# A change to a kernel

A Trainium2 kernel in Tile. Each change is traced through the code before it is run; then its result is given, and at the end why.

## The inputs

From the reference program:

~~~python
D_MODEL = 1024
BATCH = 1
SEQ = 1024
DEPTH = 2
N_MIXERS = 2
RMS_EPS = 1e-6
ROPE_THETA = 10000.0
Q_BLOCK = 128
MAX_POS_OFFSET = 4096
DA_HEADS = 8
DA_QK_DIM = 64
DA_V_DIM = 2 * DA_QK_DIM
DA_WIDTH = DA_HEADS * DA_V_DIM
MLA_HEADS = 8
MLA_Q_LORA = 384
MLA_KV_LORA = 256
MLA_NOPE = 128
MLA_ROPE = 64
MLA_V = 128
MLA_WIDTH = MLA_HEADS * MLA_V
MLA_IN = MLA_Q_LORA + MLA_KV_LORA + MLA_ROPE + MLA_WIDTH
kernel_name = "hybrid_diffattn_mla_adaln_encoder"
_drawn_inputs = setup_inputs
def setup_inputs(seed: int = 0) -> dict:
    key = jax.random.key(seed)
    ks = jax.random.split(key, 24)
    f32 = jnp.float32
    nrm = lambda k, shape, fan_in: jax.random.normal(k, shape, f32) * (fan_in ** -0.5)
    gain = lambda k, n: 1.0 + 0.02 * jax.random.normal(k, (n,), f32)
    D = D_MODEL
    x = jax.random.normal(ks[0], (BATCH, SEQ, D), f32)
    c = jax.random.normal(ks[1], (BATCH, D), f32)
    offs = jax.random.randint(ks[2], (BATCH, 1), 0, MAX_POS_OFFSET, dtype=jnp.int32)
    positions = offs + jnp.arange(SEQ, dtype=jnp.int32)[None, :]
    return {
        "x": x,
        "c": c,
        "positions": positions,
        "ada_w0": nrm(ks[3], (D, 3 * D), D),
        "ada_b0": 0.02 * jax.random.normal(ks[4], (3 * D,), f32),
        "norm_g0": gain(ks[5], D),
        "w_in0": nrm(ks[6], (D, 4 * DA_WIDTH), D),
        "lam_q1": 0.1 * jax.random.normal(ks[7], (DA_QK_DIM,), f32),
        "lam_k1": 0.1 * jax.random.normal(ks[8], (DA_QK_DIM,), f32),
        "lam_q2": 0.1 * jax.random.normal(ks[9], (DA_QK_DIM,), f32),
        "lam_k2": 0.1 * jax.random.normal(ks[10], (DA_QK_DIM,), f32),
        "subln_g": gain(ks[11], DA_V_DIM),
        "w_out0": nrm(ks[12], (DA_WIDTH, D), DA_WIDTH),
        "ada_w1": nrm(ks[13], (D, 3 * D), D),
        "ada_b1": 0.02 * jax.random.normal(ks[14], (3 * D,), f32),
        "norm_g1": gain(ks[15], D),
        "w_in1": nrm(ks[16], (D, MLA_IN), D),
        "q_a_norm_g": gain(ks[17], MLA_Q_LORA),
        "w_q_b": nrm(ks[18], (MLA_Q_LORA, MLA_HEADS * (MLA_NOPE + MLA_ROPE)), MLA_Q_LORA),
        "kv_a_norm_g": gain(ks[19], MLA_KV_LORA),
        "w_kv_b": nrm(ks[20], (MLA_KV_LORA, MLA_HEADS * (MLA_NOPE + MLA_V)), MLA_KV_LORA),
        "w_out1": nrm(ks[21], (MLA_WIDTH, D), MLA_WIDTH),
        "final_norm_g": gain(ks[22], D),
    }
def setup_inputs(seed=0):
    import zlib
    import numpy as np
    out = dict(_drawn_inputs(seed))
    spreads = {}
    factors = {'ada_b0': 2.765,
     'norm_g0': 6.017,
     'lam_q1': 200.0,
     'lam_k1': 64.0,
     'lam_q2': 8.0,
     'lam_k2': 8.0,
     'subln_g': 6.983,
     'ada_b1': 4.924,
     'norm_g1': 8.0,
     'q_a_norm_g': 8.0,
     'kv_a_norm_g': 8.0,
     'final_norm_g': 19.962}
    for name, (base, spread) in spreads.items():
        noise = np.random.default_rng([zlib.crc32(name.encode()), seed]).standard_normal(out[name].shape)
        drawn = base * np.exp(spread * noise) if base else spread * noise
        out[name] = __import__('jax').numpy.asarray(drawn.astype(out[name].dtype))
    for name, factor in factors.items():
        out[name] = (out[name] * factor).astype(out[name].dtype)
    return out
~~~

## The kernel

This version passes the check below. Parts that the changes do not touch are left out, as marked.

~~~python
import math
from contextlib import ExitStack, nullcontext
import numpy as np
import concourse.bass as bass
import concourse.tile as tile
from concourse import mybir
from concourse._compat import with_exitstack
from concourse.masks import make_identity
F32 = mybir.dt.float32
F32R = mybir.dt.float32r
I32 = mybir.dt.int32
BF16 = mybir.dt.bfloat16
# ... lines 13 to 15 left out
PSUM = bass.MemoryType.PSUM
DRAM = bass.MemoryType.DRAM
P = 128
D = 1024
T = 1024
NT = T // P
KT = D // P
HF = 512
NH = 8
# ... lines 25 to 29 left out
VEC, NVEC = {}, 0
# ... lines 31 to 35 left out
DEF1 = 0
FILL0 = ((1, 2, 1, 1, 1, 0), (1, 1, 1, 1, 1, 1)) * 3 + ((1, 2, 1, 1, 1, 0), (1, 1, 1, 1, 1, 0))
FILL1 = ((1, 0, 1, 0), (0, 1, 0, 0)) * 4
SPL1 = 2
Z_PRE = 16
# ... lines 41 to 55 stand in the diff
G1_AT = 7
VB = (3, 3)
WV1 = 3
ADA_B = 4
X1_AT = 6
HL_V = (0, 1)
# ... lines 62 to 67 stand in the diff
SKEW = 1
PADL = 96 // 4
PADR = 96 // 4
GUARD = 2.0 ** 40
# ... lines 72 to 75 left out
def f32v(ap):
    return ap.bitcast(F32)
@with_exitstack
def trunk(ctx: ExitStack, tc: tile.TileContext, A, out):
    nc = tc.nc
    SP, PE, V, S, G = nc.sync, nc.tensor, nc.vector, nc.scalar, nc.gpsimd
    def pool(stack, name, bufs=1, side="left", space=None):
        kw = dict(name=name, bufs=bufs, reuse_waits="tile")
        if space is not None:
            kw["space"] = space
            if space == DRAM:
                kw.pop("reuse_waits")
        else:
            kw["side"] = side
        return stack.enter_context(tc.tile_pool(**kw))
# ... lines 91 to 95 left out
    ps = None
    NB = {}
    psa = pool(ctx, "psacc", bufs=1, space=PSUM)
    turn = 0
    def psum(name, **tags):
        nonlocal ps, turn
        pst.close()
        NB.clear()
        NB.update(tags)
        turn = 0
        ps = pool(pst, name, bufs=1, space=PSUM)
    def bank(tag, name, shape=None):
        nonlocal turn
        if tag == "acc":
            turn += 1
            if (turn - 1) % (2 + NB.get("accx", 0)) < 2:
                return psa.tile([P, HF], F32, name=name, tag="acc", bufs=2)
            tag = "accx"
        return ps.tile(shape or [P, HF], F32, name=name, tag=tag, bufs=NB[tag])
    dr = pool(ctx, "dr", bufs=1, space=DRAM)
    padr = pool(ctx, "padr", side="right")
# ... lines 117 to 123 stand in the diff
    ident = const.tile([P, P], F32, name="ident")
    make_identity(nc, ident)
    ones = const.tile([P, P], F32, name="ones")
    V.memset(ones, 1.0)
# ... lines 128 to 131 left out
    def part(name):
        lo, n = VEC[name]
        return vec[:, lo : lo + n]
    mods = []
    for l in range(2):
        a_ = const.tile([P, KT], F32, name=f"moda{l}")
        b_ = const.tile([P, KT], F32, name=f"modb{l}")
        mods.append((part(f"norm_g{l}"), part(f"ada_bsh{l}"), part(f"ada_bsc{l}"), a_, b_))
    g8 = const.tile([P, 1], F32, name="g8")
    V.tensor_scalar(g8, part("subln_g"), 0.5 * (1.0 - LAM0) * math.sqrt(P) / GUARD, None, op0=ALU.mult)
    qag, kvg, inv = part("q_a_norm_g"), part("kv_a_norm_g"), part("inv")
# ... lines 143 to 145 left out
    def rsqrt(w, n):
        y = sm.tile([P, n], F32, name="rq_y")
        G.tensor_tensor(out=y, in0=w, in1=mhalf[:, :n], op=ALU.pow)
        return y
    def rsqrt8k(w):
        y, u = sm.tile([P, 1], F32, name="rq_y"), sm.tile([P, 1], F32, name="rq_t")
        V.tensor_scalar(y.bitcast(I32), w.bitcast(I32), -0.5, float(0x5F3759DF), op0=ALU.mult, op1=ALU.add)
        for c in (3.0, 12.0, 768.0):
# ... lines 154 to 163 stand in the diff
    def in_turn(ins):
        return tc.keep_in_program_order(ins) if mk else ins
    def load_strip(srcs, nks, wp=None, pair_of=None):
        return split_strip(fetch_strip(srcs, nks), wp, pair_of)
    def fetch_strip(srcs, nks):
        raws = []
        for src, nk in zip(srcs, nks):
            raw = wst.tile([P, HF], F32, name="wraw", tag="wraw", bufs=2)
            fetch_strip.last = SP.dma_start(raw[:, : nk * P], src).ins
            raws.append((raw, nk))
        return raws
    def split_strip(raws, wp=None, pair_of=None):
        hi, lo = [], []
        for raw, nk in raws:
            h_, l_ = split_raw(raw, nk, wp, pair_of)
            hi += h_
            lo += l_
        return hi, lo
    def split_raw(raw, nk, wp=None, pair_of=None):
        hi, lo = [], []
# ... lines 184 to 187 left out
            h_ = (wp or wst).tile([P, HF], F32R, name="wh", tag="whl", bufs=4 if wp else 6)
            l_ = (wp or wst).tile([P, HF], F32R, name="wl", tag="whl", bufs=4 if wp else 6)
        with behind("S"):
            cp = S.copy(h_[:, :n], raw[:, :n])
        sub = (V if pair_of else G).tensor_sub(l_[:, :n], raw[:, :n], f32v(h_[:, :n]))
# ... lines 193 to 197 left out
        load_strip.last = cp.ins
        return hi, lo
    def strip_half(w, rhs, half):
        hi, lo = w
        acc = bank("acc", "acc")
# ... lines 203 to 207 left out
    def gen_half(w, rhs, half, consume):
        hi, lo = w
# ... lines 210 to 220 left out
        raws = items[n][0]()
        for i, (_, rhs, consume) in enumerate(items):
# ... lines 223 to 235 left out
        def __init__(self):
            self.q = []
        def add(self, *entries):
            self.q += entries
        def tick(self):
            if self.q:
                t = self.q.pop(0)
                if t:
                    t()
# ... lines 245 to 247 left out
    side = Side()
    class Stream:
        def __init__(self, gen):
            self.gen = gen
            self.count = 0
        def step(self, n):
            for _ in range(n):
                if next(self.gen, self) is self:
                    return
                self.count += 1
                side.tick()
    def rope(rp, acc, half, scale, eng=G):
        cs = slice(half * HF, half * HF + HF)
        raw = rp.tile([P, HF], F32, name="rp_raw", tag="rp", bufs=6)
# ... lines 262 to 294 left out
    def store_v(l, sp, acc, tt, fh, tag="vst", bufs=None):
# ... lines 296 to 304 left out
        vt = []
        for th in range(2):
            t = vp.tile([P, 2, 4, P], F32R, name="vt", tag="vt", bufs=3)
# ... lines 308 to 317 left out
        mk["V"] = V.tensor_sub(ptl[kh][:, :, dst], tr, f32v(pth[kh][:, :, dst])).ins
# ... lines 319 to 325 left out
    def softmax_part(ap_, s_ps, zs, bufs=3):
# ... lines 327 to 339 left out
    def mod_load(src, mp, nb, tag="ada"):
        w = mp.tile([P, D], F32, name="ada", tag=tag, bufs=nb)
        mod_load.last = SP.dma_start(w, src).ins
        return w
    def mod_dot(w, bias, acc, c_):
        return V.tensor_tensor_reduce(out=w, in0=w, in1=c_, scale=0.5, scalar=bias, op0=ALU.mult, op1=ALU.add, accum_out=acc)
    def mod_pair(l, j, ws, c_):
        g, bsh, bsc, a_, b_ = mods[l]
# ... lines 348 to 350 left out
        return V.scalar_tensor_tensor(out=a_[:, js], in0=a_[:, js], scalar=1.0, in1=g[:, js], op0=ALU.add, op1=ALU.mult).ins
    def gen_mods(load, c2):
        g, bsh, bsc, a_, b_ = mods[1]
# ... lines 354 to 362 left out
    def norm_x(ss, xs, on_act=()):
        y = inv_rms(ss, len(xs))
        for j, x_ in enumerate(xs):
# ... lines 366 to 370 left out
    def h_chunk(l, xn4, k, dst, hp, sub=G, wide=False, act=False, f32=None):
        _, _, _, a_, b_ = mods[l]
# ... lines 373 to 380 left out
        hh, hl = dst
# ... lines 382 to 405 left out
        for i, piece in enumerate(x_):
# ... lines 407 to 412 left out
            junk = p1.tile([P, D], BF16, name="junk", tag="junk", bufs=1)
            return S.activation(junk[:, :n], piece, AF.Square, accum_out=dst)
        junk = p1.tile([P, D], BF16, name="junk2", tag="h32", bufs=2)
        return V.tensor_tensor_reduce(out=junk[:, :n], in0=piece, in1=piece, scale=1.0, scalar=0.0, op0=ALU.mult, op1=ALU.add, accum_out=dst)
# ... lines 417 to 422 left out
        raw = p1b.tile([P, HF], F32, name="wvr", tag="wvr", bufs=2)
        SP.dma_start(raw, src)
        return raw
    def load_wv(src, eng=G):
        return split_wv(fetch_wv(src), eng)
    def split_wv(raw, eng=G):
# ... lines 429 to 436 left out
        for _ in range(n):
# ... lines 438 to 465 left out
        V.scalar_tensor_tensor(out=ang, in0=kk, scalar=-C3, in1=ang, op0=ALU.mult, op1=ALU.add)
# ... lines 467 to 473 left out
        fs = slice(f * HF, f * HF + HF)
# ... lines 475 to 569 left out
        k0, (wh, wl) = k - SKEW, wv0[k - SKEW]
        hh, hl = h0[k0][0]
        for tt in range(4):
# ... lines 573 to 575 left out
        PE.matmul(kacc, wk0[0][k0], hh, start=k0 == 0, stop=False)
        PE.matmul(kacc, wk0[1][k0], hh, start=False, stop=False)
        for tt in range(4):
            PE.matmul(vacc[tt], hl[:, tt * P : (tt + 1) * P], wh, start=False, stop=k0 == KT - 1)
        PE.matmul(kacc, wk0[0][k0], hl, start=False, stop=k0 == KT - 1)
# ... lines 581 to 598 left out
    for tt in range(4):
# ... lines 600 to 613 left out
    for tt in range(4):
        store_v(0, p1b, vacc[tt], 4 + tt, 0)
    def v0_tile(tt, fh, wv):
        half, tl = tt // 4, tt % 4
        acc = bank("acc", "vps")
# ... lines 619 to 648 left out
        gz = wst.tile([P, HF], F32, name="gz", tag="gz", bufs=3)
        S.activation(th, acc, AF.Tanh, scale=0.5)
        V.scalar_tensor_tensor(out=gz, in0=th, scalar=1.0, in1=acc, op0=ALU.add, op1=ALU.mult)
# ... lines 652 to 668 left out
    for i, _ in enumerate(gen_half(wk0, h0, 1, lambda acc: k_done(0)(acc, 1))):
# ... lines 670 to 673 left out
    for i, _ in enumerate(gen_half(wq0, h0, 1, lambda acc: q_done(0)(acc, 1))):
# ... lines 675 to 699 left out
    def q_tile(h, half, ti, zz, ep, mid=lambda i: None):
# ... lines 701 to 715 left out
        V.tensor_scalar(z1, z1, z0, neglam[:, 0:1], op0=ALU.mult, op1=ALU.mult)
        combined.append(V.scalar_tensor_tensor(out=e0, in0=e1, scalar=z1[:, 0:1], in1=e0, op0=ALU.mult, op1=ALU.add).ins)
        return e0
    first, combined = [], []
    for tt in range(8):
        if tt == V_LATE:
            psum("ps2", sc=2, tr=1, pv=1)
            zz0 = sm.tile([P, 4], F32, name="zz")
            first += [zz0, q_tile(0, 0, 0, zz0, a0a)]
        for _ in range(MODS[tt]):
            next(mods_g)
# ... lines 727 to 729 left out
    assert next(mods_g, 0) == 0
# ... lines 731 to 734 left out
    def finish(o, y, l, h, half, dst, ap_, dgs):
        if dst is None:
            b, rb = bcast_rows(ap_, y, "osq", 4)
            def scale():
# ... lines 739 to 760 stand in the diff
    def head_out(o_, o, sq):
        S.activation(sq, o_, AF.Square, scale=1.0 / GUARD)
        S.mul(o, o_, g8[:, 0:1])
    def subln(o, sq, zz, half, h, dst):
        if dst is None:
            in_turn(G.tensor_mul(o, o, GZ[h][half]))
        else:
            V.tensor_mul(o, o, GZ[h][half])
        def rest():
            pt = bank("acc" if dst is None else "tr", "ssq")
            for j in range(4):
                PE.matmul(pt[:, j : j + 1], sq[:, j * P : (j + 1) * P], ones[:, 0:1], start=True, stop=True)
            w = sm.tile([P, 4], F32, name="sl_w")
            fin = sm.tile([P, 4], F32, name="sl_f")
            V.tensor_mul(fin, zz, zz)
            V.scalar_tensor_tensor(out=w, in0=fin, scalar=P * EPS / GUARD ** 2, in1=pt[:, 0:4], op0=ALU.mult, op1=ALU.add)
            V.scalar_tensor_tensor(out=fin, in0=fin, scalar=FMAX / GUARD ** 2, in1=w, op0=ALU.mult, op1=ALU.is_ge)
            V.tensor_scalar(w, w, 3.0e38, None, op0=ALU.min)
            y = rsqrt(w, 4)
            in_turn(G.tensor_mul(y, y, fin))
            finish(o, y, 0, h, half, dst, a0b if dst is None else None, sq)
        if dst is None and h < NH - 1:
            hooks.append(rest)
        else:
            rest()
    class Tail:
        def __init__(self, qp, t, e, zz, c):
            self.qp, self.t, self.e, self.zz, self.c = qp, t, e, zz, c
            self.mate = tails[1]
# ... lines 790 to 794 left out
        def pv(self, kh):
# ... lines 796 to 804 left out
            cs = slice((qp % 2) * 256, (qp % 2) * 256 + 256)
# ... lines 806 to 810 left out
        prev, last = tails
# ... lines 812 to 823 left out
        prev, last = tails
# ... lines 825 to 850 left out
                zz = first.pop(0) if first else sm.tile([P, 4], F32, name="zz")
# ... lines 852 to 895 left out
    def load_ot(dst, src):
        for part_, src_ in zip(dst, src):
            SP.dma_start(f32v(part_), src_)
    class OutW:
        def __init__(self, l, pre, npre, nraw):
            self.l, self.pre, self.npre, self.nraw, self.late, self.nlate = l, pre, npre, nraw, None, 0
            self.gb = pre.tile([P, D], F32, name="gb", tag="gb", bufs=1)
            SP.dma_start(self.gb, gateS[l][None, :].to_broadcast([P, D]))
        def fetch(self, f, h):
            raw = self.pre.tile([P, HF], F32, name="wor", tag="wor", bufs=self.nraw)
            SP.dma_start(raw, A[f"w_out{self.l}"][f, h])
            return raw
        def load(self, f, h, spare=False):
            return self.split(self.fetch(f, h), h, spare)
        def split(self, raw, h, spare=False):
            early = h < self.npre
            nb = 2 * self.npre if early else self.nlate
            wpool, tag = (self.pre if early else self.late), "wo"
            if spare:
                wpool, tag, nb = wst, "whl", 6
            hi = wpool.tile([P, HF], F32R, name="woh", tag=tag, bufs=nb)
            lo = wpool.tile([P, HF], F32R, name="wol", tag=tag, bufs=nb)
            with behind("S"):
                S.copy(hi, raw)
            in_turn(G.tensor_sub(lo, raw, f32v(hi)))
            return hi, lo
    def mm_o(acc, OT, W, h, gi, i, n=slice(0, HF)):
        oh, ol = OT[h][gi]
        c_ = slice(i * P, (i + 1) * P)
        mm3(acc[:, n], oh[:, c_], ol[:, c_], W[h][0][:, n], W[h][1][:, n], h == 0, h == NH - 1)
    class Pre:
        def __init__(self, OT, W0):
            self.OT, self.W0, self.accs, self.n = OT, W0, [], 0
        def step(self):
            if not self.accs:
                self.accs = [bank("acc", "oacc") for _ in range(2)]
            for i in range(2):
                mm_o(self.accs[i], self.OT, self.W0, self.n, 0, i)
            self.n += 1
    def out_proj(OT, ow, W0, pre, wpool, xpool, nlate, nx, xsrc, tile_done, group_done):
        nonlocal turn
        ow.late, ow.nlate = wpool, nlate
        for gi in range(2):
            fulls = []
            for i in range(4):
                full = xpool.tile([P, D], F32, name="xfull", tag="xfull", bufs=nx)
                SP.dma_start(full, xsrc[gi * 4 + i])
                fulls.append(full)
            for f in range(2):
                fs = slice(f * HF, (f + 1) * HF)
                first = gi == f == 0
                accs = list(pre.accs) if first else []
                if first:
                    turn = len(accs)
                accs += [bank("acc", "oacc") for _ in range(4 - len(accs))]
# ... lines 951 to 982 stand in the diff
    def xt2k(name):
        return xp.tile([P, HF], F32R, name=name, tag="x", bufs=16)
    def pair(pl, name):
        return pl.tile([P, HF], F32R, name=name + "h"), pl.tile([P, HF], F32R, name=name + "l")
    def extra0(i):
        nonlocal xp, ow
        if i < Z_LAST:
            return
        if i == Z_LAST:
            stream0.step(99)
            side.flush()
            stW.close()
            stH.close()
            xp = pool(stX, "xp", side="right")
            OT.extend([(xt2k("oth0"), xt2k("otl0")), None] for _ in range(NH))
            op = pool(stO, "OT0", side="right")
            for h in EARLY:
                OT[h][1] = pair(op, f"ot{h}_")
            o7.append(op.tile([P, HF], F32, name="o7"))
# ... lines 1002 to 1008 stand in the diff
        for _ in range(PRE0[i]):
            pre0.step()
    def pre_plan(ot, ow, npre, W0):
        plan, raws = [], []
        for h in range(len(ot) + 2):
            if h < len(ot):
                plan.append(ot[h])
            if h < npre + 3:
                plan.append(lambda h=h: raws.append(ow.fetch(0, h)))
            if 2 <= h < npre + 5:
                plan.append(lambda h=h - 2: W0.append(ow.split(raws[h], h, h >= npre)))
        return plan
    EARLY = (0, 1, 2, NH - 1)
    OT, W0, o7, todo, ow = [], [], [], [], None
    pre0 = Pre(OT, W0)
    def late0(o_, zz):
        o, sq = o7
        head_out(o_, o, sq)
# ... lines 1027 to 1033 stand in the diff
    kpp = pool(ctx, "kpp")
    KP = [kpp.tile([P, HF], F32R, name=f"kps{f}") for f in range(2)]
    psum("ps3", accx=3, tr=2, m=1)
    sth = ExitStack()
    h1p = pool(sth, "h1")
    h1 = [[pair(h1p, f"h1_{k}"), None] for k in range(KT)]
    st3x = ExitStack()
    p3x = pool(st3x, "p3x")
    st3 = ExitStack()
    p3 = pool(st3, "p3")
# ... lines 1044 to 1052 stand in the diff
    w4, h1f, lm = [], {}, {}
    def strip1(i, wpool=None):
        return load_strip([A["w_s1"][i, f] for f in range(2)], [4, 4], wpool)
    def group0(gi, fulls):
        fulls = [[x_] for x_ in fulls]
        norm_x(ss1[gi], fulls, (2, 3) if gi else ())
        def chunk(k):
            if gi == 1:
                h1[k][1] = xt2k("h1h"), xt2k("h1l")
                h1f[k] = ut(f"h1f{k}", dt=F32)
            lm["V"] = h_chunk(1, fulls, k, h1[k][gi], p3x, V, f32=h1f[k] if gi else None)
        if gi == 0:
            side.add(*[None] * G_WAIT)
# ... lines 1066 to 1072 stand in the diff
    stO.close()
    stC = ExitStack()
    up = pool(stC, "u", side="right")
    def ut(name, spare=False, dt=F32R):
        return up.tile([P, HF], dt, name=name, tag="us" if spare else "u", bufs=4 if spare else 20)
    TC = {}
    cS = dr.tile([5, 2, 2, P, HF], F32, name="cS")
    stw = ExitStack()
    wp = pool(stw, "wp1", side="right")
    stL = ExitStack()
    lr = pool(stL, "lora", side="right")
# ... lines 1084 to 1086 left out
    def kp_half(half, acc):
        rot, fin = rope(wp, acc, half, 1.0)
        def g():
            rot()
            r = fin()
            hi = rpt("kp_h", F32R)
            V.tensor_copy(hi, r)
            V.tensor_copy(KP[half][0:64], r[0:64])
            V.tensor_sub(KP[half][64:128], r[64:128], f32v(hi[64:128]))
# ... lines 1096 to 1102 left out
    def combos():
# ... lines 1104 to 1116 left out
        def step(n, k, x, y, dst, y2=None, x2=None):
            t = tmp4(f"t{n}f")
            with stage("V"):
                V.tensor_sub(t, x, y)
                if y2 is not None:
                    V.tensor_sub(t, t, y2)
                if x2 is not None:
                    V.tensor_add(t, t, x2)
            if todo_:
                split_t()
            todo_.append((n, k, t, dst))
            return t
# ... lines 1129 to 1150 left out
        for k, _ in enumerate(gen_half(w, h1, half, consume)):
# ... lines 1152 to 1158 left out
        def put(i, half, acc):
            t = rpt("craw") if dst and i == 0 else lr.tile([P, HF], F32, name="craw", tag="craw", bufs=7)
            S.copy(t, acc)
            craw[i][half] = t
            if i == 0:
                sums[half] = lr.tile([P, HF], F32, name="csum", tag="csum", bufs=2)
                lm["S"] = S.activation(sums[half], acc, AF.Square).ins
            else:
                s2 = rpt("csq")
                lm["S"] = S.activation(s2, acc, AF.Square).ins
                lm["V"] = V.tensor_add(sums[half], sums[half], s2).ins
# ... lines 1170 to 1183 left out
            def split():
                for i in range(n):
                    t = craw[i][half]
                    hi = p4.tile([P, HF], F32R, name="c_h", tag="zraw", bufs=6)
                    S.copy(hi, t)
                    V.tensor_sub(t.bitcast(F32R), t, f32v(hi))
                    SP.dma_start(cS[dst + i, half, 0], f32v(hi))
                    SP.dma_start(cS[dst + i, half, 1], t)
# ... lines 1192 to 1204 left out
        for _ in gen_half(w4[1], h1, 0, put):
# ... lines 1206 to 1211 left out
        for _ in range(17):
            side.add(None, None, lambda: next(cg), None, None)
        accs = []
        for _ in gen_half(w4[0], h1, 1, accs.append):
# ... lines 1216 to 1228 left out
        for half in range(2):
            def put(acc, half=half):
                SP.dma_start(zS[h, half], silu_gate(wp, acc))
# ... lines 1232 to 1240 left out
        for _ in range(1, NH // 2):
# ... lines 1242 to 1255 left out
        S.activation(th, c_, AF.Tanh, scale=0.5)
        V.scalar_tensor_tensor(out=dst, in0=th, scalar=1.0, in1=c_, op0=ALU.add, op1=ALU.mult)
# ... lines 1258 to 1261 left out
        hi, lo = zq.pop(0)
        zq.append(next(zw, None))
        acc = bank("acc", "zacc")
# ... lines 1265 to 1271 left out
        acc = product(h1q(1, 0))
# ... lines 1273 to 1279 left out
        acc = product(TC[3])
# ... lines 1281 to 1283 left out
        acc = product(TC[1])
# ... lines 1285 to 1305 left out
        acc = bank("acc", "vps")
# ... lines 1307 to 1313 left out
        for i, half in order:
# ... lines 1315 to 1318 left out
    def late_z(i):
        if i == 0:
            load_ck(CK, 3, [(k, half) for half in range(2) for k in range(2)])
            for name, nk in (("w_qr", 3), ("w_kn", 2), ("w_qn", 3)):
                raw = p4.tile([P, HF], F32, name="zraw", tag="zraw", bufs=6)
# ... lines 1324 to 1335 left out
    for tt in range(NT):
# ... lines 1337 to 1339 left out
    cg2 = [ut("c2h", True, F32) for _ in range(2)]
    gw = [ut("gwh", True, F32) for _ in range(2)]
    gcol1 = sm.tile([P, KT], F32, name="gcol", tag="gcol", bufs=1)
    def gate_steps():
        for i in range(2):
            SP.dma_start(cg2[i], A["c"][:, i * HF : i * HF + HF].to_broadcast([P, HF]))
        yield
        yield
        for i in range(2):
            with behind("S"):
                S.activation(gw[i], cg2[i], AF.Tanh, scale=0.5)
        yield
        for i in range(2):
            with behind("V"):
                V.scalar_tensor_tensor(out=cg2[i], in0=gw[i], scalar=1.0, in1=cg2[i], op0=ALU.add, op1=ALU.mult)
        for j in range(KT):
            yield
            for i in range(2):
                SP.dma_start(gw[i], A["ada_g1"][j, :, i * HF : i * HF + HF])
            yield
            yield
            js = slice(j, j + 1)
            for i in range(2):
# ... lines 1363 to 1368 stand in the diff
    KN, QN, QP, late_q = {}, {}, {}, []
    def kn_done(h):
        def f(acc, half):
            hi, lo = xt2k("kn_h"), xt2k("kn_l")
            S.copy(hi, acc)
            V.tensor_sub(lo, acc, f32v(hi))
            KN.setdefault(h, [None, None])[half] = (hi, lo)
        return f
    def qn_done(h):
        def f(acc, half):
            hi, lo = xt2k("qn_h"), xt2k("qn_l")
            S.mul(hi, acc, SC1)
            V.scalar_tensor_tensor(out=lo, in0=acc, scalar=SC1, in1=f32v(hi), op0=ALU.mult, op1=ALU.subtract)
            QN.setdefault(h, [None, None])[half] = (hi, lo)
# ... lines 1383 to 1426 left out
    def attn1(h, fills, extra=None, late=None):
        def open_(half):
            ctx_["gz"] = wst.tile([P, HF], F32, name="gz1", tag="gz", bufs=3)
            SP.dma_start(ctx_["gz"], zS[h, half])
        def close(half, o_, zz):
            if late and half == 1:
                ctx_["late"] = late(o_, zz, ctx_["gz"])
                return
            o = ap2.tile([P, HF], F32, name="o1", tag="o", bufs=2)
            V.scalar_tensor_tensor(out=o, in0=o_, scalar=0.5, in1=ctx_["gz"], op0=ALU.mult, op1=ALU.mult)
            V.reciprocal(zz, zz)
            finish(o, zz, 1, h, half, None, ap2, None)
        ctx_ = dict(pool=ap, l=1, h=h, open=open_, close=close)
        for qp in range(4):
            half = qp // 2
            if qp % 2 == 0:
                zz = first1.pop(0) if first1 else sm.tile([P, 4], F32, name="zz1")
            for t in range(2):
                ti = (qp * 2 + t) % 4
                fl = fills(qp * 2 + t)
                def fill(i):
                    if fl[i]:
                        stream1.step(fl[i])
                if first1:
                    e = first1.pop()
                else:
                    e = scores1(h, half, ti, zz)
                    fill(0)
                    after_scores(fill, 1)
                tails[:] = [tails[1], Tail(qp, t, e, zz, ctx_)]
                if extra:
                    extra(qp * 2 + t)
        if late:
            run_tails(lambda i: extra(8 + i))
            while hooks:
                hooks.pop(0)()
            return ctx_["late"]
    stream1.step(6)
    v1_left = list(range(NT))
    for n, steps in zip(V1_AT, (steps1[0] - 6, 0)):
        for tt in v1_left[:n]:
            v1_tile(tt, 1, ap, "pt", 6)
        del v1_left[:n]
        stream1.step(steps)
    side.flush()
    psum("ps5", sc=2, tr=1, pv=1)
    zz0 = sm.tile([P, 4], F32, name="zz1")
    first1 += [zz0, scores1(0, 0, 0, zz0)]
    for tt in v1_left:
# ... lines 1476 to 1481 stand in the diff
            late_q.pop(0)()
        stream1.step(sum(steps1[: h + 2]) - stream1.count)
    assert next(gate1, 0) == 0
    stw.close()
# ... lines 1486 to 1500 stand in the diff
            pre1.step()
    def late1(o_, zz, gz):
        o, dgs = o7
# ... lines 1504 to 1551 stand in the diff
    pst.close()
_ROPE_INV = (10000.0 ** (-np.arange(32) / 32)).astype(np.float32)
def layout(inputs):
    I = {k: np.asarray(v) for k, v in inputs.items()}
    ca = np.ascontiguousarray
    A = {}
# ... lines 1558 to 1568 left out
    A["x"] = ca(I["x"].reshape(NT, P, D))
    small = {}
    A["c"] = ca(I["c"].reshape(1, D))
    A["pos"] = ca(np.repeat(I["positions"].reshape(4, 256), 32, axis=0))
    for l in range(2):
# ... lines 1574 to 1582 left out
        wo = I[f"w_out{l}"]
# ... lines 1584 to 1608 left out
    A = layout(inputs)
# ... lines 1610 to 1618 left out
~~~

## The check

Each version is built for the chip and then run in the instruction-level simulator with its race detector on. The run must end, and the outputs must be finite and agree with the reference within bounds. A version can fail by a data race, a semaphore race, a deadlock, NaN or inf, wrong values, a read of memory that it has not written, or a refusal by the build. The simulator fills memory that was never written with NaN and refuses most reads of bytes that still belong to an earlier tile. Tile gives a tile its slot at its first write; tiles of one tag take their slots in the order in which the code first writes them, while other ready work may be reordered; a deadlock over slots is found when the kernel is built.

## Change 1, to the kernel above

~~~diff
--- before.py
+++ after.py
@@ -41,15 +41,12 @@
 V_LATE = 6
 MODS = (2, 1, 1, 1, 0, 0, 0, 0)
 V1_AT = (3, 2)
-OT1_AT = 5
 NORM_AT = 4
 PRE0 = (0, 0, 0, 0, 0, 0, 1, 1, 1, 2, 1)
-PRE1 = (0,0,0,0,0,0,1,1,1,1,1)
+PRE1 = (0, 0, 0, 0, 0, 0, 0, 1, 1, 1, 1)
 OW0 = (3, 4)
 OP0 = (6, 4)
-OW1 = (2, 4)
-OP1 = (12, 4)
-LAST = [(((0, 1, 2, 3), 0, HF),), (((0, 1), 0, HF), ((2,), 0, HF), ((3,), 0, 256), ((3,), 256, HF))]
+LAST1 = (((0, 1), 0, HF), ((2,), 0, HF), ((3,), 0, 256), ((3,), 256, HF))
 Z_LAST = 4
 FILL7 = ((0, 1, 1, 1, 1, 0),) * 4
 G_WAIT = 3
@@ -62,6 +59,7 @@
 SKEW1 = 3
 X_ACT0 = (0, 2)
 X_CUT = 256
+PAIR_AT = 4
 WARM = (8, 9)
 SIN_AT = (4, 5, 7)
 FIN_LAG = 1
@@ -117,7 +115,10 @@
     padr.tile([P, PADR], F32, name="padr")
     wst = pool(ctx, "wst", side="right")
     vS = [[dr.tile([4, 2, P, 2, 4, P], F32, name=f"vS{l}_{f}") for f in range(2)] for l in range(2)]
-    oS = [dr.tile([NH, 2, 2, P, HF], F32, name=f"oS{l}") for l in range(2)]
+    oS = dr.tile([NH, 2, 2, P, HF], F32, name="oS")
+    oF = dr.tile([NH, 2, P, HF], F32, name="oF")
+    tS = dr.tile([7, 4, P, HF], F32, name="tS")
+    sS = dr.tile([4, 3, P, HF], F32, name="sS")
     x1S = dr.tile([NT, P, D], F32, name="x1S")
     zS = dr.tile([NH, 2, P, HF], F32, name="zS")
     gateS = [dr.tile([D], F32, name=f"gateS{l}") for l in range(2)]
@@ -154,10 +155,10 @@
             V.tensor_scalar(u, w, y[:, 0:1], y[:, 0:1], op0=ALU.mult, op1=ALU.mult)
             V.scalar_tensor_tensor(out=y, in0=u, scalar=-c, in1=y, op0=ALU.add, op1=ALU.mult)
         return y
-    def mm3(psum, ah, al, bh, bl, first, last):
-        PE.matmul(psum, ah, bh, start=first, stop=False)
-        PE.matmul(psum, ah, bl, start=False, stop=False)
-        mm3.last = PE.matmul(psum, al, bh, start=False, stop=last).ins
+    def mm3(psum, ah, al, bh, bl, first, last, skip=False):
+        PE.matmul(psum, ah, bh, start=first, stop=False, skip_group_check=skip)
+        PE.matmul(psum, ah, bl, start=False, stop=False, skip_group_check=skip)
+        mm3.last = PE.matmul(psum, al, bh, start=False, stop=last, skip_group_check=skip).ins
     mk = {}
     def behind(eng):
         return tc.issue_after(mk[eng]) if eng in mk else nullcontext()
@@ -739,22 +740,27 @@
                 in_turn(G.tensor_mul(t3(o), t3(o), rb))
                 hooks.append(split)
             def split():
+                if l == 1:
+                    SP.dma_start(oF[h, half], o)
+                    return
                 with behind("S"):
                     S.copy(b.bitcast(F32R), o)
                 in_turn(G.tensor_sub(o.bitcast(F32R), o, b))
-                SP.dma_start(oS[l][h, half, 0], b)
-                SP.dma_start(oS[l][h, half, 1], o)
+                SP.dma_start(oS[h, half, 0], b)
+                SP.dma_start(oS[h, half, 1], o)
             if l == 0 and (h, half) >= (NH - 2, 1):
                 hooks.append(lambda: hooks.append(scale))
             else:
                 hooks.append(scale)
             return
-        rb = bank("m", "rb")
+        rb = bank("z" if l else "m", "rb")
         for j in range(4):
             js = slice(j * P, (j + 1) * P)
             V.tensor_scalar(dgs[:, js], ident, y[:, j : j + 1], None, op0=ALU.mult)
             PE.matmul(rb[:, js], ones, dgs[:, js], start=True, stop=True)
         V.tensor_mul(o, o, rb)
+        if l == 1:
+            return
         hi, lo = dst
         S.copy(hi, o)
         V.tensor_sub(lo, o, f32v(hi))
@@ -951,32 +957,16 @@
                 W = []
                 for h in range(NH):
                     W.append(W0[h] if first and h < len(W0) else ow.load(f, h))
-                last = gi == 1 and f == 1
-                def resid(i, a=0, b=HF, acc=None):
+                for h in range(NH):
+                    for i in range(2 if first and h < pre.n else 0, 4):
+                        mm_o(accs[i], OT, W, h, gi, i)
+                    side.tick()
+                for i in range(4):
                     y = wpool.tile([P, HF], F32, name="oy", tag="oy", bufs=2)
-                    cs = slice(f * HF + a, f * HF + b)
-                    V.tensor_mul(y[:, a:b], (acc or accs[i])[:, a:b], ow.gb[:, cs])
-                    add = V.tensor_add(fulls[i][:, cs], fulls[i][:, cs], y[:, a:b])
-                    tile_done(gi * 4 + i, fulls[i], cs.start, cs.stop, add)
-                if last:
-                    for tiles, a, b in LAST[ow.l]:
-                        part = None
-                        if a:
-                            part = bank("acc", "oaccb")
-                        for h in range(NH):
-                            for i in tiles:
-                                mm_o(part or accs[i], OT, W, h, gi, i, slice(a, b))
-                            if h % 2 or len(tiles) == 4:
-                                side.tick()
-                        for i in tiles:
-                            resid(i, a, b, part)
-                else:
-                    for h in range(NH):
-                        for i in range(2 if first and h < pre.n else 0, 4):
-                            mm_o(accs[i], OT, W, h, gi, i)
-                        side.tick()
-                    for i in range(4):
-                        resid(i)
+                    V.tensor_mul(y, accs[i], ow.gb[:, fs])
+                    V.tensor_add(fulls[i][:, fs], fulls[i][:, fs], y)
+                    if f:
+                        tile_done(gi * 4 + i, fulls[i])
             group_done(gi, fulls)
     stX, stO = ExitStack(), ExitStack()
     xp = None
@@ -1002,7 +992,7 @@
             o7.append(op.tile([P, HF], F32, name="sq7"))
             pw = pool(stO, "pw0", side="right")
             ow = OutW(0, pw, *OW0)
-            ot = [lambda h=h: load_ot(OT[h][0], [oS[0][h, 0, i] for i in range(2)]) for h in range(NH - 1)]
+            ot = [lambda h=h: load_ot(OT[h][0], [oS[h, 0, i] for i in range(2)]) for h in range(NH - 1)]
             todo.extend(pre_plan(ot, ow, OW0[0], W0))
         for _ in range(-(-len(todo) // max(1, 7 - i))):
             todo.pop(0)()
@@ -1027,7 +1017,7 @@
         return lambda: subln(o, sq, zz, 1, NH - 1, OT[NH - 1][1])
     tail0 = attn0(NH - 1, lambda i: FILL7[i] if i < Z_LAST else (0,) * 6, extra0, late0)
     mk.clear()
-    load_ot(OT[NH - 1][0], [oS[0][NH - 1, 0, i] for i in range(2)])
+    load_ot(OT[NH - 1][0], [oS[NH - 1, 0, i] for i in range(2)])
     st2b.close()
     st2a.close()
     stG.close()
@@ -1044,9 +1034,7 @@
     for h in range(3, NH - 1):
         OT[h][1] = pair(p3, f"ot{h}_")
     ss1 = [sm.tile([P, 4], F32, name="ss1") for _ in range(2)]
-    def done0(tt, full, a, b, add):
-        if b < D:
-            return
+    def done0(tt, full):
         SP.dma_start(x1S[tt], full)
         junk = p3.tile([P, D], BF16, name="tjunk", tag="tjunk", bufs=1)
         S.activation(junk, full, AF.Square, accum_out=ss1[tt // 4][:, tt % 4 : tt % 4 + 1])
@@ -1066,7 +1054,7 @@
         side.add(*[lambda k=k: chunk(k) for k in ((0, 4, 1, 5, 2, 6, 3, 7) if gi else range(KT))])
         if gi == 0:
             side.add(lambda: w4.append(strip1(0)), None, lambda: w4.append(strip1(1, h1p)))
-    ot = [lambda h=h: load_ot(OT[h][1], [oS[0][h, 1, i] for i in range(2)]) for h in range(NH - 1)]
+    ot = [lambda h=h: load_ot(OT[h][1], [oS[h, 1, i] for i in range(2)]) for h in range(NH - 1)]
     side.add(None, None, *ot[:3], tail0, *ot[3:])
     out_proj(OT, ow, W0, pre0, p3, p3x, *OP0, [A["x"][tt] for tt in range(NT)], done0, group0)
     st3.close()
@@ -1363,6 +1351,51 @@
                 with behind("V"):
                     mod_dot(gw[i], part("ada_bg1")[:, js] if i == 0 else gcol1[:, js], gcol1[:, js], cg2[i])
         SP.dma_start(gateS[1].rearrange("(p j) -> p j", p=P), gcol1)
+        yield
+        gb = [ut("gb", True, F32) for _ in range(2)]
+        for f in range(2):
+            SP.dma_start(gb[f], gateS[1][None, f * HF : f * HF + HF].to_broadcast([P, HF]))
+        for h in range(4):
+            (b11, b12), (b21, b22) = b_ = [[ap3.tile([P, HF], F32, name="ob", tag="ob", bufs=8) for _ in range(2)] for _ in range(2)]
+            for m in range(2):
+                for f in range(2):
+                    SP.dma_start(b_[m][f], A["w_out1"][f, 4 * m + h])
+            yield
+            for f in range(2):
+                for m in range(2):
+                    in_turn(G.tensor_mul(b_[m][f], b_[m][f], gb[f]))
+            yield
+            for n, t in ((0, b11), (1, b21), (4, b22)):
+                SP.dma_start(tS[n, h], t)
+            t2 = ap3.tile([P, HF], F32, name="ot2", tag="ob", bufs=8)
+            in_turn(G.tensor_sub(b12, b12, b11))
+            in_turn(G.tensor_sub(t2, b22, b12))
+            yield
+            for n, t in ((3, b12), (2, t2)):
+                SP.dma_start(tS[n, h], t)
+            in_turn(G.tensor_sub(b11, t2, b11))
+            in_turn(G.tensor_sub(b21, b21, t2))
+            yield
+            for n, t in ((5, b11), (6, b21)):
+                SP.dma_start(tS[n, h], t)
+            yield
+        yield from pair_steps(0)
+        yield
+        yield from pair_steps(1)
+    def pair_steps(h):
+        a = [ap3.tile([P, HF], F32, name="oa", tag="ob", bufs=8) for _ in range(4)]
+        a11, a12, a21, a22 = a
+        for t, (hh, half) in zip(a, ((h, 0), (h + 4, 0), (h, 1), (h + 4, 1))):
+            SP.dma_start(t, oF[hh, half])
+        yield
+        in_turn(G.tensor_add(a22, a21, a22))
+        in_turn(G.tensor_sub(a21, a11, a21))
+        in_turn(G.tensor_sub(a11, a22, a11))
+        in_turn(G.tensor_sub(a12, a12, a11))
+        yield
+        for n, t in ((0, a22), (1, a11), (2, a21), (3, a12)):
+            SP.dma_start(sS[n, h], t)
+        yield
     gate1 = gate_steps()
     st5 = ExitStack()
     ap = pool(st5, "attn1")
@@ -1476,6 +1509,7 @@
         v1_tile(tt, 1, ap, "pt", 6)
     stv.close()
     ap2 = pool(st5, "attn1b")
+    ap3 = pool(st5, "attn1c")
     for h in range(NH - 1):
         attn1(h, lambda i: FILL1[i], lambda i: next(gate1, None))
         while late_q:
@@ -1486,15 +1520,89 @@
     stC.close()
     stO = ExitStack()
     op = pool(stO, "OT1", side="right")
-    OT1 = [[pair(op, f"o1a{h}"), pair(op, f"o1b{h}") if h == NH - 1 else None] for h in range(NH)]
+    class Seven:
+        def __init__(self):
+            self.raws, self.A, self.W = {}, {}, {}
+            self.kept = {n: [None] * 4 for n in range(7)}
+        def fetch_a(self, n, h):
+            raw = self.kept[n][h]
+            if raw is None:
+                raw = self.raw()
+                src = {0: lambda: oF[h, 0], 1: lambda: oF[4 + h, 0], 6: lambda: oF[4 + h, 1]}.get(n, lambda: sS[(None, None, 1, 0, 3, 2)[n], h])
+                SP.dma_start(raw, src())
+            self.raws[n, h, "A"] = raw
+        def fetch_w(self, n, h):
+            raw = self.raw()
+            SP.dma_start(raw, tS[n, h])
+            self.raws[n, h, "W"] = raw
+        def split_a(self, n, h, eng=V):
+            raw = self.raws.pop((n, h, "A"))
+            if n in (2, 3, 6):
+                hi, lo = xt2k("oah"), xt2k("oal")
+            else:
+                hi, lo = [op.tile([P, HF], F32R, name="oa" + x_, tag="ab", bufs=16) for x_ in "hl"]
+            self.put(raw, hi, lo, eng)
+            self.A.setdefault(n, []).append((hi, lo))
+        def split_w(self, n, h):
+            raw = self.raws.pop((n, h, "W"))
+            hi, lo = self.home(n, h)
+            self.put(raw, hi, lo, G)
+            self.W.setdefault(n, []).append((hi, lo))
+        def put(self, raw, hi, lo, eng):
+            with behind("S"):
+                S.copy(hi, raw)
+            sub = eng.tensor_sub(lo, raw, f32v(hi))
+            if eng is G:
+                in_turn(sub)
+        def fetch(self, n):
+            for h in range(4):
+                self.fetch_a(n, h)
+                self.fetch_w(n, h)
+        def split(self, n):
+            for h in range(4):
+                self.split_a(n, h)
+                self.split_w(n, h)
+        def mm(self, n, acc, h, i, c=slice(0, HF), start=False):
+            (oh, ol), (wh, wl) = self.A[n][h], self.W[n][h]
+            r = slice(i * P, (i + 1) * P)
+            mm3(acc[:, c], oh[:, r], ol[:, r], wh[:, c], wl[:, c], start and h == 0, h == 3, True)
+    class Pre7:
+        n = 0
+        def step(self):
+            if not self.n:
+                self.accs = [bank("acc", "oy") for _ in range(2)]
+            for i in range(2):
+                sv.mm(0, self.accs[i], self.n, i, start=True)
+            self.n += 1
+    pw = pool(stO, "pw1", side="right")
+    sv = Seven()
+    sv.raw = lambda: pw.tile([P, HF], F32, name="wor", tag="wor", bufs=4)
+    def early_w(n, h):
+        pl, tag, nb = (pw, "wo", 4) if h < 2 else (wst, "whl", 6)
+        return [pl.tile([P, HF], F32R, name="wo" + x_, tag=tag, bufs=nb) for x_ in "hl"]
+    sv.home = early_w
     o7 = [op.tile([P, HF], F32, name="o17"), op.tile([P, HF], F32, name="dg17")]
-    pw = pool(stO, "pw1", side="right")
-    ow = OutW(1, pw, *OW1)
-    W0 = []
-    pre1 = Pre(OT1, W0)
-    ot = [lambda h=h: load_ot(OT1[h][0], [oS[1][h, 0, i] for i in range(2)]) for h in range(NH - 1)]
-    todo = pre_plan(ot, ow, OW1[0], W0)
+    a21_, a11_, a12_ = [op.tile([P, HF], F32, name=f"o1k{i}") for i in range(3)]
+    pre1 = Pre7()
+    todo = []
+    pair2 = pair_steps(2)
+    for h in range(4):
+        if h == 3:
+            todo.append(lambda: SP.dma_start(a11_, oF[3, 0]))
+            sv.raws[0, 3, "A"] = a11_
+        else:
+            todo.append(lambda h=h: sv.fetch_a(0, h))
+        todo.append(lambda h=h: sv.fetch_w(0, h))
+        if h:
+            todo += [lambda h=h: sv.split_a(0, h - 1, G), lambda h=h: sv.split_w(0, h - 1)]
+    todo += [lambda: SP.dma_start(a21_, oF[3, 1]), lambda: sv.fetch_a(1, 0), lambda: sv.split_a(0, 3, G), lambda: sv.split_w(0, 3)]
+    for h in range(1, 4):
+        if h < 3:
+            todo.append(lambda h=h: sv.fetch_a(1, h))
+        todo.append(lambda h=h: sv.split_a(1, h - 1, G))
     def extra1(i):
+        if PAIR_AT <= i < 8:
+            next(pair2, None)
         for _ in range(-(-len(todo) // max(1, 7 - i))):
             todo.pop(0)()
         for _ in range(PRE1[i]):
@@ -1504,48 +1612,122 @@
         V.scalar_tensor_tensor(out=o, in0=o_, scalar=0.5, in1=gz, op0=ALU.mult, op1=ALU.mult)
         def f():
             V.reciprocal(zz, zz)
-            finish(o, zz, 1, NH - 1, 1, OT1[NH - 1][1], None, dgs)
+            finish(o, zz, 1, NH - 1, 1, o, None, dgs)
+            V.tensor_add(dgs, a21_, o)
+            V.tensor_sub(a21_, a11_, a21_)
+            V.tensor_sub(a11_, dgs, a11_)
+            V.tensor_sub(a12_, a12_, a11_)
+            for n, t in ((2, a11_), (3, dgs), (4, a12_), (5, a21_), (6, o)):
+                sv.kept[n][3] = t
         return f
     tail1 = attn1(NH - 1, lambda i: (0, 0, 0, 0), extra1, late1)
     mk.clear()
-    load_ot(OT1[NH - 1][0], [oS[1][NH - 1, 0, i] for i in range(2)])
+    SP.dma_start(a12_, oF[NH - 1, 0])
     st5.close()
-    psum("ps6", accx=5, m=1)
+    psum("ps6", y=2, z=4)
     st6 = ExitStack()
     p6 = pool(st6, "p6")
-    for h in range(NH - 1):
-        OT1[h][1] = pair(p6, f"o1b{h}")
-    side.add(None, None, tail1, *[None] * OT1_AT, *[lambda h=h: load_ot(OT1[h][1], [oS[1][h, 1, i] for i in range(2)]) for h in range(NH - 1)])
+    xs_ = [p6.tile([P, D], F32, name=f"x1_{tt}") for tt in range(NT)]
+    sv.raw = lambda: p6.tile([P, HF], F32, name="wor", tag="wor", bufs=8)
+    sv.home = lambda n, h: [p6.tile([P, HF], F32R, name="wo" + x_, tag="wo", bufs=16) for x_ in "hl"]
     fg = p6.tile([P, D], F32, name="fg")
     SP.dma_start(fg, A["final_norm_g"].to_broadcast([P, D]))
     G.tensor_scalar(fg, fg, -1.0 / 8192, None, op0=ALU.mult)
     held = []
     w_ = [p6.tile([P, 1], F32, name=f"tw{tt}") for tt in range(NT)]
-    def done1(tt, full, a, b, add):
+    halves = [slice(0, HF), slice(HF, D)]
+    def add_to(tt, acc, f, a=0, b=HF, piece=False):
+        full = xs_[tt]
+        cs = slice(f * HF + a, f * HF + b)
+        add = V.tensor_add(full[:, cs], full[:, cs], acc[:, a:b])
+        if not piece:
+            return
+        early = tt // 4
         ss = sm.tile([P, 1], F32, name="tss")
         junk = p6.tile([P, HF], BF16, name="tjunk", tag="tjunk", bufs=1)
-        S.activation(junk[:, : b - a], full[:, a:b], AF.Square, accum_out=ss)
-        if tt == NT - 1 and b == D:
+        S.activation(junk[:, : b - a], full[:, cs], AF.Square, accum_out=ss)
+        final = f != early and b == HF
+        if final and tt == NT - 1:
             with tc.issue_after(add.ins):
                 held.pop()()
         w = w_[tt]
-        if a == 0:
+        if f == early:
             V.tensor_scalar(w, ss, 1.0 / D, EPS, op0=ALU.mult, op1=ALU.add)
-            G.tensor_mul(full[:, a:b], full[:, a:b], fg[:, a:b])
+            G.tensor_mul(full[:, cs], full[:, cs], fg[:, cs])
         else:
             V.scalar_tensor_tensor(out=w, in0=ss, scalar=1.0 / D, in1=w, op0=ALU.mult, op1=ALU.add)
-        if b == D:
+        if final:
             y = rsqrt8k(w)[:, 0:1]
+            c1, c2_ = halves[early], halves[1 - early]
             def second():
-                V.scalar_tensor_tensor(out=full[:, HF:], in0=full[:, HF:], scalar=y, in1=fg[:, HF:], op0=ALU.mult, op1=ALU.mult)
-                SP.dma_start(out[tt][:, HF:], full[:, HF:])
+                V.scalar_tensor_tensor(out=full[:, c2_], in0=full[:, c2_], scalar=y, in1=fg[:, c2_], op0=ALU.mult, op1=ALU.mult)
+                SP.dma_start(out[tt][:, c2_], full[:, c2_])
             if tt == NT - 2:
                 held.append(second)
             else:
                 second()
-            S.mul(full[:, :HF], full[:, :HF], y)
-            SP.dma_start(out[tt][:, :HF], full[:, :HF])
-    out_proj(OT1, ow, W0, pre1, p6, p6, *OP1, [x1S[tt] for tt in range(NT)], done1, lambda gi, fulls: None)
+            S.mul(full[:, c1], full[:, c1], y)
+            SP.dma_start(out[tt][:, c1], full[:, c1])
+    def load_x1(g):
+        for tt in range(4 * g, 4 * g + 4):
+            SP.dma_start(xs_[tt], x1S[tt])
+    sv.raws[1, 3, "A"] = a12_
+    for h in range(4):
+        sv.fetch_w(1, h)
+    sv.split_a(1, 3)
+    for h in range(4):
+        sv.split_w(1, h)
+    for h in range(3):
+        sv.fetch_a(2, h)
+    load_x1(0)
+    Y = pre1.accs + [ps.tile([P, HF], F32, name="oy", tag="y", bufs=2) for _ in range(2)]
+    for h in range(4):
+        for i in range(2 if h < pre1.n else 0, 4):
+            sv.mm(0, Y[i], h, i, start=True)
+        if h == 2:
+            tail1()
+    for i in range(4):
+        add_to(i, Y[i], 0)
+    for h in range(4):
+        sv.fetch_w(2, h)
+    sv.fetch_a(2, 3)
+    sv.split(2)
+    Z = [bank("z", "oz") for _ in range(4)]
+    for h in range(4):
+        for i in range(4):
+            sv.mm(1, Z[i], h, i, start=True)
+        if h == 1:
+            sv.fetch(3)
+    for i in range(4):
+        add_to(i, Z[i], 0, piece=True)
+    sv.split(3)
+    for h in range(4):
+        for i in range(4):
+            sv.mm(2, Y[i], h, i)
+        if h == 1:
+            load_x1(1)
+            sv.fetch(4)
+    for i in range(4):
+        add_to(i, Y[i], 1)
+    Z = [bank("z", "oz") for _ in range(4)]
+    for n, first, rows, acc, f, piece in ((3, True, 4, Z, 1, False), (4, False, 0, Z, 1, True), (5, False, 4, Y, 1, True)):
+        sv.split(n + 1)
+        for i in range(4):
+            for h in range(4):
+                sv.mm(n, acc[i], h, i, start=first)
+            if n == 5 and i == 3:
+                a_ = LAST1[-1][1]
+                add_to(NT - 1, Y[3], 0, a_, HF)
+            add_to(rows + i, acc[i], f, piece=piece)
+            if i == 1 and n < 5:
+                sv.fetch(n + 2)
+    for tiles, a, b in LAST1:
+        acc = {i: bank("z", "oyb") if a else Y[i] for i in tiles}
+        for h in range(4):
+            for i in tiles:
+                sv.mm(6, acc[i], h, i, slice(a, b), start=a > 0)
+        for i in tiles:
+            add_to(4 + i, acc[i], 0, a, b, piece=True)
     st6.close()
     stO.close()
     stX.close()
~~~

### Trace

1. Hunks in order.
   - Constants: `OT1_AT`, `OW1`, `OP1` and `LAST` go; `LAST1` and `PAIR_AT = 4` come; `PRE1` starts at 7.
   - DRAM: `oS` becomes layer 0 only; `oF`, `tS` and `sS` are added.
   - `mm3`: gains `skip_group_check`.
   - `finish`: layer 1 stores unsplit `o` to `oF`; `rb` comes from tag `z`.
   - `out_proj`, `done0`: the column pieces go.
   - `gate_steps`: weights are gated and combined into `tS`; `pair_steps` writes `sS`.
   - `ap3`: a new pool, tag `ob`, 8 slots.
   - `Seven`, `Pre7`, `extra1`, `late1`: seven products replace eight head products.
   - Tail: banks `y=2, z=4`, `p6` tags `wor` 8 and `wo` 16, residual tiles `xs_`.

2. Is the algebra right? From `pair_steps`: a22 = a21+a22 = S1, a21 = a11-a21 = S3, a11 = S1-a11 = S2, a12 = a12-S2 = S4, stored at `sS` 0, 2, 1, 3. From the weights: `b12-b11` = T1 (`tS` 3), `b22-T1` = T2 (2), `T2-b11` = b22-b12 = T3 (5), `b21-T2` = -T4 (6). The index `(None, None, 1, 0, 3, 2)[n]` pairs n=2 S2·T2, 3 S1·T1, 4 S4·b22, 5 S3·T3; n=6 takes a22·(-T4). These are Winograd's seven products.

3. The sums. Y = a11b11; rows 0-3, f=0 receive Y, then Z = a12b21. Y += S2T2 goes to rows 0-3, f=1. Z = S1T1 goes to rows 4-7, f=1; Z += S4b22 goes to rows 0-3, f=1. Y += S3T3 goes to rows 4-7, f=1; Y += -a22T4 goes to rows 4-7, f=0. All four quadrants agree. For tile 7 columns 256:512, `add_to(NT - 1, Y[3], 0, a_, HF)` adds Y before n=6, and bank `oyb` then adds n=6 alone. Nothing is counted twice.

4. Gate. The old code multiplied the accumulator by column gate `ow.gb`; now `b_[m][f]` is multiplied by `gb[f]`, covering the same columns. This is linear, so it is equivalent.

5. Does `assert next(gate1, 0) == 0` hold? Yields: 3, then 8×3 = 24 (27), one after the `gateS` store (28), 4×5 (48), pair 0's three (51), one (52), pair 1's three (55). `extra` runs 8 times for 7 heads, 56 calls. Call 56 exhausts the generator and the assert sees 0.

6. Are `oF` reads traced after their writes? Call 49 (head 6, i=0) reads heads 0 and 4, both long finished. Call 53 (head 6, i=4) reads `oF[5, 1]`. `tails[:] = [tails[1], Tail(...)]` keeps two tiles, so head 5's last tile closes around tile 1 of head 6; `scale` and `split` are hooks after that. The lines popping hooks are left out; about two tiles remain. Pair 2 at `PAIR_AT` 4 of head 7 has the same lag for `oF[6, 1]`. Head 7 half 0 is read into `a12_` only after `while hooks`. No printed line shows a read ahead of its store.

7. `todo` has 14+4+5 = 23 entries, popped 4,4,3,3,3,3,3 for i=0..6. The last, `split_a(1, 2, G)`, follows `fetch_a(1, 2)`. `wor` with 4 slots: four fetches, then splits of h=0 precede the next two; each later fetch finds an earlier split traced. `split_a(0, 3)` runs at i=4 and `split_w(0, 3)` at i=5, both before the first `Pre7` step at i=7. Early weights take 4 `wo` and 4 of 6 `whl` slots.

8. Could `ob` deadlock? Each h takes 4+1 of 8 slots. The next h's loads wait for the previous stores, which wait only on earlier GpSimd work; `in_turn` order therefore points backwards. `gb` takes two of the four `us` slots, which `cg2` and `gw` free after the last `mod_dot`s. No cycle.

9. Head 7's kept operands. `finish(..., o, None, dgs)` returns after `V.tensor_mul(o, o, rb)`. Then `dgs` = S1, `a21_` = S3, `a11_` = S2, `a12_` = S4. Are the originals already consumed? `split_a(0, 3)` read `a11_` in `todo`; `split_a(1, 3)` read `a12_` before `tail1()`. `fetch_a(2, 3)` comes after `tail1()`, so `kept` is filled. The overwrite order closes.

10. Tail slots. `p6` `wor`: 4 weights + 3 activations = 7; after n=1's splits, 3+4 = 7 for each product. `wo` 16 holds two products: product 3 reuses 1 after `mm(1)`, 4 reuses 2, 5 reuses 3, 6 reuses 4, each split traced after the older matmuls. `ab`: n=4 reuses 0, n=5 reuses 1. `x`: n=2 and 3, then 6 reuses 2. No forward wait.

11. PSUM. 2 acc + 2 y + 4 z = 8 banks. `z` order is `rb`, four Z, four Z, `oyb`; each predecessor is drained by then. Does accumulating after `stop=True` and a read break the sum? The Trainium skill's PSUM page says `last_mm` has no effect, VectorE leaves the written bits alone, and a synchronised read in mid-group is allowed. Each Y bank is started once over all 512 columns; `oyb` is started and read in 256:512 only. `mm3` passes the skip flag for these groups.

12. Norm order. Rows 0-3 have `early = 0`: f=0 sets `w` at n=1, f=1 ends at n=4. Rows 4-7 have `early = 1`: f=1 sets `w` at n=5, f=0 ends in `LAST1`; tile 7 at b=256 adds, at b=512 is final. `held` is filled by tile 6 and popped by tile 7. `load_x1(1)` precedes the rows 4-7 adds.

13. Space at the end, bytes: `p6` 32768+16384+32768+4096+1024 and small tiles = about 87296; `op` 43008; `pw` 16384; `xp` 32768; printed `wst` tags 22528; `kpp` 4096. Sum 206080, before `const`, `sm` and `padr`, printed as small tiles. Some allocations are left out. `ap3` adds 16384 during attention, whose total cannot be formed. GpSimd's new operands are all SBUF.

14. Layer 0: `tile_done(gi * 4 + i, fulls[i])` fires at f=1 and matches `done0(tt, full)`; `oS[h, ...]` is consistent throughout.

15. No printed line fails. The riskiest new access is the `oF[5, 1]` / `oF[6, 1]` load at i=4; the two-tile tail lag covers it, apart from hidden hook pops. Space in attention is the second risk. The forecast is a pass.

Verdict before the run: it passes the check (chance of passing: 75 in 100).

### Result

The version passed the check. It also gave the right result on a Trainium2 chip.

## Why change 1 passed

A near version deadlocked:

~~~text
DeadlockException: Deadlock detected!
Tile ot2_12402 (needed by I-12404, InstTensorTensor from kernel.py::1372) is waiting for a slot of tag 'ob' of pool 'attn1c' (bufs=8); all of that tag's slots are held by oa_12322, oa_12323, oa_12324, oa_12325, ob_12254, ob_12255, ob_12256, ob_12257.
Tile vt_13196 (needed by I-13197, InstDMACopy from kernel.py::309) is waiting for a slot of tag 'vt' (without tag= or offset=, a tile's tag is its name) of pool 'attn1' (bufs=3); all of that tag's slots are held by vt_12741, vt_12743, vt_13194.
[cut]
~~~

From that version to this one:

~~~diff
--- before.py
+++ after.py
@@ -156,8 +156,8 @@
             V.scalar_tensor_tensor(out=y, in0=u, scalar=-c, in1=y, op0=ALU.add, op1=ALU.mult)
         return y
-    def mm3(psum, ah, al, bh, bl, first, last):
-        PE.matmul(psum, ah, bh, start=first, stop=False)
-        PE.matmul(psum, ah, bl, start=False, stop=False)
-        mm3.last = PE.matmul(psum, al, bh, start=False, stop=last).ins
+    def mm3(psum, ah, al, bh, bl, first, last, skip=False):
+        PE.matmul(psum, ah, bh, start=first, stop=False, skip_group_check=skip)
+        PE.matmul(psum, ah, bl, start=False, stop=False, skip_group_check=skip)
+        mm3.last = PE.matmul(psum, al, bh, start=False, stop=last, skip_group_check=skip).ins
     mk = {}
     def behind(eng):
@@ -1380,4 +1380,7 @@
                 SP.dma_start(tS[n, h], t)
             yield
+        yield from pair_steps(0)
+        yield
+        yield from pair_steps(1)
     def pair_steps(h):
         a = [ap3.tile([P, HF], F32, name="oa", tag="ob", bufs=8) for _ in range(4)]
@@ -1508,13 +1511,6 @@
     ap2 = pool(st5, "attn1b")
     ap3 = pool(st5, "attn1c")
-    pairs = {}
-    def extra_pair(h, i):
-        if h >= 5 and i >= PAIR_AT:
-            next(pairs.setdefault(h, pair_steps(h - 5)), None)
-    def extra_h(h, i):
-        next(gate1, None)
-        extra_pair(h, i)
     for h in range(NH - 1):
-        attn1(h, lambda i: FILL1[i], lambda i: extra_h(h, i))
+        attn1(h, lambda i: FILL1[i], lambda i: next(gate1, None))
         while late_q:
             late_q.pop(0)()
@@ -1570,5 +1566,5 @@
             (oh, ol), (wh, wl) = self.A[n][h], self.W[n][h]
             r = slice(i * P, (i + 1) * P)
-            mm3(acc[:, c], oh[:, r], ol[:, r], wh[:, c], wl[:, c], start and h == 0, h == 3)
+            mm3(acc[:, c], oh[:, r], ol[:, r], wh[:, c], wl[:, c], start and h == 0, h == 3, True)
     class Pre7:
         n = 0
@@ -1590,4 +1586,5 @@
     pre1 = Pre7()
     todo = []
+    pair2 = pair_steps(2)
     for h in range(4):
         if h == 3:
@@ -1605,6 +1602,6 @@
         todo.append(lambda h=h: sv.split_a(1, h - 1, G))
     def extra1(i):
-        if i < 8:
-            extra_pair(NH - 1, i)
+        if PAIR_AT <= i < 8:
+            next(pair2, None)
         for _ in range(-(-len(todo) // max(1, 7 - i))):
             todo.pop(0)()
~~~

The delicate place is tag `ob` of `ap3`, with `bufs=8`. One weight trip needs five slots, four `ob` and one `ot2`; one `pair_steps` needs four `oa`. Interleaved, that is nine.

The near version did interleave them: `extra_h` called `next(gate1, None)` and then `extra_pair`, which starts at head 5, i=4. By the yield count that is call 45, when the last weight trip has loaded its four blocks (call 44) and `ot2` comes at call 46. The four `oa` tiles are first written in between. The message lists exactly four `oa` and four `ob` holders, with `ot2` waiting.

No holder could leave. `ot2` is written by `in_turn(G.tensor_sub(t2, b22, b12))`; `b22` and `b12` are read there, and `b11` and `b21` are read with `t2` afterwards. The `oa` subtractions are kept behind it by `in_turn`. The message names the tag and holders, so this is firm; that the trip is h=3 is counted from the code. The waiting `vt` line is likely a consequence.

In this version `yield from pair_steps(0)` stands after the weight loop. Its `oa` tiles still wait for slots, but every store that frees them is already traced and needs only earlier work. The deciding rule, first writes in code order within one tag, comes from the check's description; the slots come from the code and message.

The trace in hindsight. Step 8 decided it: it asked whether `ob` could deadlock and found that the waits point backwards. It counted only the weight trips, "4+1 of 8 slots", and did not add the four `oa` tiles of `pair_steps`, which is where the near version broke. Step 15 instead ranked the `oF` loads as the riskiest access.

The recounts agree: 55 yields against 56 calls, 23 `todo` entries, eight banks, 206080 bytes.

Step 6 rested on left-out hook-popping lines and step 13 on left-out allocations. The pass settles both for the simulator: the loads read correct data and the pools fit. The chip's right result is reported separately.

To carry over. When two generators share one tag, count the slots of both at each interleaving; if one needs a further slot before the other's stores are traced and their instructions are kept in program order, check that the holders can be freed first.
